# A change to a kernel

A Trainium2 kernel in raw Bass. Each change is traced through the code before it is run; then its result is given, and at the end why.

## The inputs

From the reference program:

~~~python
D_MODEL = 1024
BATCH = 1
SEQ = 256
DEPTH = 1
CHUNK = 64
HEAD_DIM = 64
N_RWKV_HEADS = 8
N_FOX_HEADS = 8
D_RWKV = N_RWKV_HEADS * HEAD_DIM
D_FOX = N_FOX_HEADS * HEAD_DIM
D_MIX = D_RWKV + D_FOX
DECAY_LORA = 64
AAA_LORA = 64
GATE_LORA = 128
R_OFF = 0
K_OFF = D_RWKV
V_OFF = 2 * D_RWKV
WD_OFF = 3 * D_RWKV
AD_OFF = WD_OFF + DECAY_LORA
GD_OFF = AD_OFF + AAA_LORA
RWKV_COLS = GD_OFF + GATE_LORA
FOX_COLS = 4 * D_FOX + N_FOX_HEADS
D_IN = RWKV_COLS + FOX_COLS
Q_BLOCK = 128
N_EXPERTS = 32
TOP_K = 4
D_EXPERT = D_MODEL
SWIGLU_ALPHA = 1.702
SWIGLU_LIMIT = 7.0
EXPERT_BLOCK = 256
NORM_EPS = 1e-6
GN_EPS = 64e-5
N_MOD = 6
kernel_name = 'hybrid_rwkv7_fox_moe_adaln_block'
_drawn_inputs = setup_inputs
def setup_inputs(seed: int = 0):
    key = jax.random.key(seed)
    ks = jax.random.split(key, 32)
    f32 = jnp.float32
    L = DEPTH
    nrm = lambda k, shape, s: jax.random.normal(k, shape, f32) * s
    gain = lambda k, shape: 1.0 + 0.05 * jax.random.normal(k, shape, f32)
    return {
        'x': nrm(ks[0], (BATCH, SEQ, D_MODEL), 1.0),
        'c': nrm(ks[1], (BATCH, D_MODEL), 1.0),
        'w_ada': nrm(ks[2], (L, D_MODEL, N_MOD * D_MODEL), D_MODEL ** -0.5),
        'b_ada': nrm(ks[3], (L, N_MOD * D_MODEL), 0.02),
        'norm1_g': gain(ks[4], (L, D_MODEL)),
        'w_in': nrm(ks[5], (L, D_MODEL, D_IN), D_MODEL ** -0.5),
        'mu_shift': jax.random.uniform(ks[6], (L, RWKV_COLS), f32),
        'w0': jax.random.uniform(ks[7], (L, D_RWKV), f32, -6.0, -1.0),
        'w2': nrm(ks[8], (L, DECAY_LORA, D_RWKV), 0.5 * DECAY_LORA ** -0.5),
        'a0': nrm(ks[9], (L, D_RWKV), 0.5),
        'a2': nrm(ks[10], (L, AAA_LORA, D_RWKV), AAA_LORA ** -0.5),
        'g2': nrm(ks[11], (L, GATE_LORA, D_RWKV), GATE_LORA ** -0.5),
        'k_k': 0.85 + nrm(ks[12], (L, D_RWKV), 0.05),
        'k_a': gain(ks[13], (L, D_RWKV)),
        'r_k': nrm(ks[14], (L, N_RWKV_HEADS, HEAD_DIM), 0.1),
        'gn_w': gain(ks[15], (L, D_RWKV)),
        'gn_b': nrm(ks[16], (L, D_RWKV), 0.02),
        'b_f': jax.random.uniform(ks[17], (L, N_FOX_HEADS), f32, 1.0, 5.0),
        'q_norm_g': gain(ks[18], (L, HEAD_DIM)),
        'k_norm_g': gain(ks[19], (L, HEAD_DIM)),
        'o_norm_g': gain(ks[20], (L, HEAD_DIM)),
        'w_out': nrm(ks[21], (L, D_MIX, D_MODEL), D_MIX ** -0.5),
        'norm2_g': gain(ks[22], (L, D_MODEL)),
        'w_router': nrm(ks[23], (L, D_MODEL, N_EXPERTS), D_MODEL ** -0.5),
        'b_router': nrm(ks[24], (L, N_EXPERTS), 0.01),
        'w_gate_up': nrm(ks[25], (L, N_EXPERTS, D_MODEL, 2 * D_EXPERT), D_MODEL ** -0.5),
        'b_gate_up': nrm(ks[26], (L, N_EXPERTS, 2 * D_EXPERT), 0.02),
        'w_down': nrm(ks[27], (L, N_EXPERTS, D_EXPERT, D_MODEL), D_EXPERT ** -0.5),
        'b_down': nrm(ks[28], (L, N_EXPERTS, D_MODEL), 0.02),
        'final_g': gain(ks[29], (D_MODEL,)),
    }
def setup_inputs(seed=0):
    import zlib
    import numpy as np
    out = dict(_drawn_inputs(seed))
    spreads = {}
    factors = {'gn_w': 2.972,
     'gn_b': 4.077,
     'q_norm_g': 4.365,
     'k_norm_g': 4.3,
     'b_router': 3.106,
     'b_gate_up': 6.822,
     'b_down': 8.0}
    for name, (base, spread) in spreads.items():
        noise = np.random.default_rng([zlib.crc32(name.encode()), seed]).standard_normal(out[name].shape)
        drawn = base * np.exp(spread * noise) if base else spread * noise
        out[name] = jnp.asarray(drawn.astype(out[name].dtype))
    for name, factor in factors.items():
        out[name] = (out[name] * factor).astype(out[name].dtype)
    return out
~~~

## The kernel

This version passes the check below. Parts that the changes do not touch are left out, as marked.

~~~python
import concourse.bass as bass
from concourse import mybir
from contextlib import ExitStack
F32 = mybir.dt.float32
F32R = mybir.dt.float32r
I32 = mybir.dt.int32
I8 = mybir.dt.int8
U32 = mybir.dt.uint32
ALU = mybir.AluOpType
ACT = mybir.ActivationFunctionType
AX = mybir.AxisListType
P = 128
D = 1024
KT = D // P
T = 256
TT = T // P
HD = 64
NH = 8
NF = NH * HD // P
# ... lines 20 to 22 left out
NU = NH * TT
# ... lines 24 to 27 left out
NQ = D // CT
# ... lines 29 to 32 left out
NADA = 6 * D // NC
NROWS = NADA - 4
NIN = 8
NOUT = D // NC
# ... lines 37 to 45 left out
NORM_EPS = 1e-6
# ... lines 47 to 50 left out
ROWS = [('c', 8), ('norm1_g', 8), ('mu_shift', 14), ('w0', 4), ('a0', 4), ('k_k', 4), ('k_a', 4),
        ('r_k', 4), ('gn_w', 4), ('gn_b', 4), ('q_norm_g', 1), ('k_norm_g', 1), ('o_norm_g', 1),
# ... lines 53 to 57 left out
def build(nc, x, c, w_ada, b_ada, norm1_g, w_in, mu_shift, w0, w2, a0, a2, g2, k_k, k_a, r_k, gn_w,
# ... lines 59 to 61 left out
    with ctx:
        sems = {}
        def S(name):
            if name not in sems:
                sems[name] = ctx.enter_context(nc.semaphore(name))
            return sems[name]
# ... lines 68 to 79 left out
        both = Region((nc.sbuf_base + 63) // 64 * 64)
# ... lines 81 to 111 left out
        x_sb = at_slot(4, "x_sb", [P, TT, D])
# ... lines 113 to 120 left out
        pf = at_slot(12, "pf", [P, 16, T])
# ... lines 122 to 124 left out
        fvt = at_slot(16, "fvt", [P, TT, NH * HD])
# ... lines 126 to 129 left out
        mix_f = at_slot(18, "mix_f", [P, NF, T])
# ... lines 131 to 135 left out
        g_f = at_slot(19, "g_f", [P, NF, T])
# ... lines 137 to 153 left out
        osq = at_slot(10, "osq", [P, NF, T])
        qkinv = at_slot(11, "qkinv", [P, 2 * T])
        oinv = at_slot(11, "oinv", [P, T], off=2048)
        yinv = at_slot(11, "yinv", [P, T], off=3072)
# ... lines 158 to 176 left out
        fz = tail("fz", [NH, T])
        ncum = tail("ncum", [NH, T])
# ... lines 179 to 181 left out
        xsq = at_slot(8, "xsq", [P, TT, D])
# ... lines 183 to 186 left out
        bfc = tail("bfc", [NH, 1])
# ... lines 188 to 195 left out
        Z1 = at_slot(3, "Z1", [P, NF, HD])
        ysq = at_slot(22, "ysq", [P, NF, T])
        mix_r = at_slot(23, "mix_r", [P, NF, T])
        yT = at_slot(21, "yT", [P, NF, T])
        x1 = at_slot(4, "x1", [P, TT, D])
        gate1 = at_slot(6, "gate1", [P, D])
        shift2 = at_slot(7, "shift2", [P, D])
        scale2 = at_slot(8, "scale2", [P, D])
        n2g = at_slot(9, "n2g", [P, D])
        h2 = at_slot(10, "h2", [P, TT, D])
        h2T = at_slot(12, "h2T", [P, KT, T])
        bgu = at_slot(14, "bgu", [NE, 2 * D])
        wr = at_slot(0, "wr", [P, KT, NE])
        bdn = at_slot(1, "bdn", [P, D])
# ... lines 210 to 236 left out
        x1q = at_slot(22, "x1q", [P, D])
        yo = at_slot(4, "yo", [P, TT, D])
        yq = at_slot(6, "yq", [P, D])
        ss3 = at_slot(7, "ss3", [P, 2])
        rs3 = at_slot(7, "rs3", [P, 2], off=64)
        mod_d = nc.dram_tensor("mod_rows", [4 * D], F32, kind="Internal").ap()
        x1_d = nc.dram_tensor("x1_rows", [T, D], F32, kind="Internal").ap()
        bank = [ctx.enter_context(nc.psum_tensor(f"bank{i}", [P, NC], F32)) for i in range(8)]
# ... lines 245 to 251 left out
        where = {u: n for n, u in enumerate(stream)}
# ... lines 253 to 256 left out
        place_of = {m: n for n, m in enumerate(ORDER)}
# ... lines 258 to 275 left out
        odd = [at_slot(n, f"odd{u}", [P, 2 * D]) for u, n in enumerate(ODD)]
# ... lines 277 to 285 left out
        x1e, gate2, fg = last[:, 0:2 * D], last[:, 2 * D:3 * D], last[:, 3 * D:4 * D]
# ... lines 287 to 291 left out
        def colof(name, i=0, n=1):
            return colv[:, ROW[name] + i:ROW[name] + i + n]
        block = ctx.enter_context(nc.Block())
        @block.sync
        def _(sp):
            sp.dma_start(x_sb[:, :, :], x[0].rearrange("(t p) n -> p t n", p=P)).then_inc(S("x_in"), 16)
            for n, (kind, j) in enumerate(stream):
# ... lines 299 to 316 left out
            for u, n in enumerate(ODD):
# ... lines 318 to 340 left out
            sp.dma_start(gate2, mod_d[3 * D:4 * D].partition_broadcast(P)).then_inc(S("end_in"), 16)
            sp.dma_start(fg, final_g.partition_broadcast(P)).then_inc(S("end_in"), 16)
# ... lines 343 to 346 left out
        def _(pool):
            made = [0]
            def step(ins):
                made[0] += 1
                ins.then_inc(S("pool_step"), 1)
                pool.wait_ge(S("pool_step"), made[0])
# ... lines 353 to 374 left out
            g.tensor_tensor(center[:, :], center[:, :], ident[:, :], ALU.add).then_inc(S("consts"), 1)
            step(g.memset(lev[:, :, :], 0))
            step(g.memset(levT[:, :, :], 0))
            for n, m in enumerate(LEVELS):
                nb = P // (2 * m)
                for t, half, lo_, hi_ in ((lev, 0, m, 2 * m - 1), (levT, 1, 0, m - 1)):
                    v = t[:, n, :].rearrange("p (b w) -> p b w", w=2 * m)[:, :, half * m:half * m + m]
                    step(g.memset(v, 1))
                    keep(v, [[-2 * m, nb], [0, m]], -lo_, 1)
                    keep(v, [[2 * m, nb], [0, m]], hi_, -1)
            for half in range(2):
                rows = slice(half * HD, half * HD + HD)
                step(g.tensor_copy(levd[rows, :, :], lev[rows, 0:len(LEVELS) - 1, rows]))
                step(g.tensor_copy(levdT[rows, :, :], levT[rows, 0:len(LEVELS) - 1, rows]))
            g.iota(slots[:, :], pattern=[[1, CAP]], base=1, channel_multiplier=0,
                   allow_small_or_imprecise_dtypes=True).then_inc(S("consts"), 1)
            g.memset(LR[:, :, :, :], 0.0).then_inc(S("LR_zero"), 1)
# ... lines 392 to 404 stand in the diff
            pool.wait_ge(S("mixf_ready"), 1)
            pool.dma_start(bgu[:, :], b_gate_up[0]).then_inc(S("late2_in"), 16)
            step(g.memset(stri[:, :], 1.0))
            keep(stri[:, :], [[1, P]], -1, -1)
            g.iota(iota_e[:, :], pattern=[[1, NE]], base=0, channel_multiplier=0,
                   allow_small_or_imprecise_dtypes=True).then_inc(S("late_consts"), 1)
            step(g.iota(least[:, :], pattern=[[CAP, MAXB]], base=0, channel_multiplier=0,
                        allow_small_or_imprecise_dtypes=True))
            g.memset(least[:, 0:1], -1.0).then_inc(S("late_consts"), 1)
            g.iota(iota_p[:, :], pattern=[[0, 1]], base=-1, channel_multiplier=1,
                   allow_small_or_imprecise_dtypes=True).then_inc(S("late_consts"), 1)
            pool.wait_ge(S("x1_ready"), 4)
            pool.dma_start(x1_d.rearrange("(t p) n -> p t n", p=P), x1[:, :, :]).then_inc(S("x1_out"), 16)
            pool.wait_ge(S("x1_out"), 16)
            def weigh(i):
                e_i = pool.value_load(items[0:1, bass.ds(i + 1, 1)], min_val=0, max_val=NE - 1)
                pool.wait_ge(S("onehot_ready"), i + 1)
                if not isinstance(i, int):
                    pool.wait_ge(S("st_mm"), i)
                for t in range(TT):
                    ins = g.tensor_tensor(gatehot[:, t, :, :], onehot[:, t, :].unsqueeze(1).to_broadcast([P, CT, CAP]),
                                          gates[:, t, bass.ds(e_i, 1)].unsqueeze(2).to_broadcast([P, CT, CAP]),
                                          ALU.mult)
                ins.then_inc(S("gatehot_ready"), 1)
# ... lines 429 to 431 left out
            weigh(0)
            with pool.Fori(1, n_it) as i:
                weigh(i)
        @block.scalar
        def _(act_e):
            a = nc.scalar
            nrows = 0
            for name, src in (('c', c[0]), ('norm1_g', norm1_g[0]), ('mu_shift', mu_shift[0]), ('w0', w0[0]),
                              ('a0', a0[0]), ('k_k', k_k[0]), ('k_a', k_a[0]), ('gn_w', gn_w[0]),
                              ('gn_b', gn_b[0]), ('b_ada', b_ada[0, 0:2 * D])):
# ... lines 442 to 465 left out
            a.activation(csil[:, :], colof('c', 0, 8), ACT.Sigmoid).then_inc(S("csig"), 1)
            act_e.wait_ge(S("ada_used"), 4)
            a.activation(first4[:, :], bank[4][:, :], ACT.Copy).then_inc(S("quarters_ready"), 1)
            act_e.wait_ge(S("modc_ready"), 1)
            for k in range(4):
                act_e.wait_ge(S("xnT"), k // 2 + 1)
                a.activation(hT[:, k, :], bank[k // 2][:, (k % 2) * T:(k % 2) * T + T], ACT.Identity,
                             bias=modc[:, k:k + 1], scale=modc[:, 8 + k:9 + k]).then_inc(S("hT_ready"), 1)
            def take_tile(n):
                m = ORDER[n]
                act_e.wait_ge(S("p_mm"), n + 1)
                if m < RT:
                    i = a.activation(pz[:, m, 1:T + 1], bank[n % 2][:, 0:T], ACT.Copy)
                elif m < INT - 1:
                    i = a.activation(pf[:, m - RT, :], bank[n % 2][:, 0:T], ACT.Copy)
                else:
                    act_e.wait_ge(S("bf_in"), 16)
                    i = a.activation(fz[:, :], bank[n % 2][0:NH, 0:T], ACT.Identity, bias=bfc[:, 0:1])
                i.then_inc(S("p_ev"), 1)
            def take_lora(q):
                act_e.wait_ge(S("lora_mm"), q + 1)
                for t in range(2):
                    m = 2 * (q % 2) + t
                    src = bank[5 + q % 3][:, t * T:(t + 1) * T]
                    if q < 2:
                        i = a.activation(logd[:, m, :], src, ACT.Sigmoid, bias=colof('w0', m))
                    elif q < 4:
                        i = a.activation(a_f[:, m, :], src, ACT.Sigmoid, bias=colof('a0', m))
                    else:
                        i = a.activation(g_f[:, m, :], src, ACT.Copy)
                i.then_inc(S("lora_ev"), 1)
            def root(t, cols, k):
                act_e.wait_ge(S("hms"), k)
                a.activation(t[:, 0:cols], t[:, 0:cols], ACT.Sqrt).then_inc(S("hrms"), 1)
# ... lines 500 to 503 left out
            a.activation(loraa[HD:P, 0, :], lora[HD:P, 0, :], ACT.Copy)
# ... lines 505 to 513 left out
            a.activation(e_b[:, :, :], dtmp[:, :, :], ACT.Exp, scale=-1.0).then_inc(S("exps"), 1)
# ... lines 515 to 520 left out
            a.activation(logd[:, :, P:T], dtmp[:, :, P:T], ACT.Exp, scale=-1.0).then_inc(S("exps"), 1)
            for n in range(8, 12):
                take_tile(n)
            root(kinv, T, 1)
# ... lines 525 to 527 left out
            act_e.dma_start(brows[:, :], b_ada[0, 2 * D:].rearrange("(r n) -> r n", n=NC)).then_inc(S("brows_in"), 16)
            def take_tm(n):
# ... lines 530 to 532 left out
                a.activation(dst, bank[b][:, :], ACT.Copy).then_inc(S("tm_ev"), 1)
# ... lines 534 to 542 left out
            for cc in range(TT):
                act_e.wait_ge(S("mv_mm"), cc + 1)
                a.activation(MV[:, cc, :], bank[2 + cc][:, :], ACT.Copy).then_inc(S("mv_ev"), 1)
            take_tile(23)
            root(qkinv, 2 * T, 2)
            def take_x(s):
# ... lines 549 to 552 left out
                a.activation(XT_[rows, s % 2, :], bank[4][rows, :], ACT.Copy).then_inc(S("x_ev"), 1)
# ... lines 554 to 564 left out
            a.activation(pf[:, 12:16, :], pf[:, 12:16, :], ACT.Sigmoid).then_inc(S("ogate"), 1)
            def soften(h):
                act_e.wait_ge(S("smax"), h + 1)
                for t in range(TT):
                    cols = slice(0, P) if t == 0 else slice(P, 3 * P)
                    i = a.activation(pr[:, h % 2, cols], pr[:, h % 2, cols], ACT.Exp,
                                     bias=rmax[:, h % 2, t:t + 1], accum_out=rsum[:, h % 2, t:t + 1])
                i.then_inc(S("sexp"), 1)
            def take_prT(h):
                act_e.wait_ge(S("pr_T"), h + 1)
                if h >= 2:
                    act_e.wait_ge(S("o_mm"), h - 1)
                a.activation(prT[:, h % 2, :], bank[5][:, 0:3 * P], ACT.Copy).then_inc(S("prT_ready"), 1)
            for h in range(4):
                take_x(8 + h)
                soften(h)
                if h:
                    take_prT(h - 1)
            soften(4)
            act_e.wait_ge(S("ada_used"), NADA)
            a.activation(last8[:, :], bank[3][:, :], ACT.Copy).then_inc(S("quarters_ready"), 1)
            take_prT(3)
# ... lines 587 to 624 stand in the diff
                if t:
                    act_e.wait_ge(S("ss_ready"), TT + t)
                a.activation(x1q[:, :], x1[:, t, :], ACT.Square, accum_out=ss2[:, t:t + 1])\
                 .then_inc(S("ss_ready"), 1)
                act_e.wait_ge(S("ms_ready"), 2 + t)
                a.activation(rs2[:, t:t + 1], ss2[:, t:t + 1], ACT.Sqrt).then_inc(S("rms_ready"), 1)
                if t == 0:
                    for n in range(2):
                        act_e.wait_ge(S("h2_T"), n + 1)
                        a.activation(h2T[:, 4 * n:4 * n + 4, 0:P], bank[n][:, :].rearrange("p (k t) -> p k t", k=4),
                                     ACT.Copy).then_inc(S("h2T_ready"), 1)
            for n in range(2):
                act_e.wait_ge(S("h2_T"), n + 3)
                a.activation(h2T[:, 4 * n:4 * n + 4, P:T], bank[2 + n][:, :].rearrange("p (k t) -> p k t", k=4),
                             ACT.Copy).then_inc(S("h2T_ready"), 1)
# ... lines 640 to 642 left out
            a.activation(gT[:, :], bank[3][:, 0:T], ACT.Copy).then_inc(S("gT_ready"), 1)
            def take_y(i):
# ... lines 645 to 647 left out
                a.activation(evy[:, :], bank[1][:, 0:NQ], ACT.Copy).then_inc(S("y_ev"), 1)
            def take_gu(i):
# ... lines 650 to 652 left out
                a.activation(evg[:, :], bank[0][:, :], ACT.Copy).then_inc(S("gu_ev"), 1)
            def take_xg(i):
                act_e.wait_ge(S("xg_mm"), i + 1)
                a.activation(xg[:, :], bank[3][:, 0:NQ], ACT.Copy).then_inc(S("xg_ready"), 1)
            def take_xT(i):
                act_e.wait_ge(S("xT_mm"), i + 1)
                a.activation(xT[:, :, :, :].rearrange("p b q c -> p (b q c)"), bank[3][:, 0:T], ACT.Copy)\
                 .then_inc(S("xT_ready"), 1)
            def take_scat(i):
                act_e.wait_ge(S("st_mm"), i + 1)
                act_e.wait_ge(S("scattered"), i + 1)
                a.activation(scat[:, :], bank[3][:, T:2 * T], ACT.Copy).then_inc(S("scat_ready"), 1)
            def sigmoid(i):
                act_e.wait_ge(S("gate_ready"), i + 1)
                a.activation(sig[:, :, :, :], gated[:, :, :, :], ACT.Sigmoid, scale=ALPHA).then_inc(S("sig_ready"), 1)
# ... lines 668 to 695 left out
        def _(dve):
            v = nc.vector
            made = [0]
            def step(ins):
                made[0] += 1
                ins.then_inc(S("dve_step"), 1)
                dve.wait_ge(S("dve_step"), made[0])
            def ts(out_, in_, s1, s2, op0, op1=None):
                return v.tensor_scalar(out_, in_, s1, s2, op0, op1) if op1 is not None \
                    else v.tensor_scalar(out_, in_, s1, None, op0)
            def stt(out_, in0, s, in1, op0, op1):
                return v.scalar_tensor_tensor(out=out_, in0=in0, scalar=s, in1=in1, op0=op0, op1=op1)
# ... lines 708 to 712 left out
            step(ts(colof('q_norm_g'), colof('q_norm_g'), HD ** -0.5, None, ALU.mult))
            dve.wait_ge(S("ss_ready"), TT)
            ts(ss[:, :], ss[:, :], 1.0 / D, NORM_EPS, ALU.mult, ALU.add).then_inc(S("ms_ready"), 1)
            dve.wait_ge(S("rms_ready"), 1)
            step(v.reciprocal(rs[:, :], rs[:, :]))
            for t in range(TT):
                ts(x_sb[:, t, :], x_sb[:, t, :], rs[:, t:t + 1], None, ALU.mult).then_inc(S("xn_ready"), 1)
            dve.wait_ge(S("csig"), 1)
            dve.wait_ge(S("consts"), 2)
            tt(csw[:, :, CAP - 1], csil[:, :], colof('c', 0, 8), ALU.mult).then_inc(S("csw_ready"), 1)
            v.tensor_reduce(sumsel[:, :], ident[:, :].rearrange("p (q c) -> p c q", q=CT)[:, 0:NROWS, :], AX.X,
                            ALU.add).then_inc(S("csw_ready"), 1)
# ... lines 725 to 728 left out
            step(tt(modc[:, :].rearrange("p (j s) -> p j s", s=4), bank[6][:, 0:16].rearrange("p (s j) -> p j s", j=4),
                    colof('b_ada', 0, 16).rearrange("p (j s) -> p j s", s=4), ALU.add))
            step(stt(modc[:, 8:16], modc[:, 8:16], 1.0, colof('norm1_g', 0, 8), ALU.add, ALU.mult))
            v.memset(ss[:, :], 0.0).then_inc(S("modc_ready"), 1)
            for k in range(4, KT):
                dve.wait_ge(S("xnT"), k // 2 + 1)
                ts(hT[:, k, :], bank[k // 2][:, (k % 2) * T:(k % 2) * T + T], modc[:, 8 + k:9 + k], modc[:, k:k + 1], ALU.mult, ALU.add)\
                    .then_inc(S("hT_rest"), 1)
            def shift(n, j):
# ... lines 738 to 743 left out
                for t, m in enumerate(tiles):
                    i = stt(dst[:, t, :], dtmp[:, t, :], colof('mu_shift', m), pz[:, m, 1:T + 1],
                            ALU.mult, ALU.add)
                i.then_inc(S("shifted"), 1)
                dve.wait_ge(S("shifted"), n + 1)
            def inverse(t, cols, k):
                dve.wait_ge(S("hrms"), k)
                step(v.reciprocal(t[:, 0:cols], t[:, 0:cols]))
                v.memset(rinv[:, 0, 0:1], 0.0).then_inc(S("inv_ready"), 1)
            def pairs_of(b):
                return bank[b][:, :].rearrange("p (m t) -> p m t", m=2)
# ... lines 755 to 757 left out
            step(ts(logd[:, :, :], logd[:, :, :], -EXPM05, None, ALU.mult))
            for m in range(NF):
                for cc in range(TT):
                    i = v.tensor_tensor_scan(cum[:, m, cc * P:(cc + 1) * P],
                                             ones[:, 0:P], logd[:, m, cc * P:(cc + 1) * P], 0.0,
                                             ALU.mult, ALU.add)
# ... lines 764 to 777 left out
            for m in range(NF):
                i = ts(kk_f[:, m, :], k_f[:, m, :], colof('k_k', m), None, ALU.mult)
# ... lines 780 to 782 left out
            for m in range(NF):
                i = ts(dtmp[:, m, :], a_f[:, m, :], -1.0, colof('k_a', m), ALU.add, ALU.mult)
            step(i)
            step(stt(k_f[:, :, :], dtmp[:, :, :], 1.0, k_f[:, :, :], ALU.add, ALU.mult))
            dve.wait_ge(S("sums_mm"), 1)
            ts(kinv[:, :], bank[2][:, 0:T], 1e-24, None, ALU.max).then_inc(S("hms"), 1)
            shift(2, 0)
            inverse(kinv, T, 1)
            for m in range(NF):
                i = stt(dtmp[:, m, :], r_f[:, m, :], colof('r_k', m), k_f[:, m, :], ALU.mult, ALU.mult)
            i.then_inc(S("pairs_ready"), 1)
            dve.wait_ge(S("sums_mm"), 3)
            for t in range(2):
                i = tt(kk_f[:, t::2, :], kk_f[:, t::2, :], pairs_of(2 + t), ALU.mult)
            step(i)
            step(tt(b_f_[:, :, :], kk_f[:, :, :], a_f[:, :, :], ALU.mult))
            dve.wait_ge(S("sums_mm"), 5)
# ... lines 800 to 805 left out
            stt(nBr[:, :, :, :].rearrange("p m c t -> p (m c t)"), b_f_[:, :, :].rearrange("p m t -> p (m t)"), -1.0,
                e_b[:, :, :].rearrange("p m t -> p (m t)"), ALU.mult, ALU.mult)
            tt(Kr[:, :, :, :], k_c, e_bc, ALU.mult).then_inc(S("A_ready"), 1)
            for t in range(2):
                tt(bonus[:, 2 * t:2 * t + 2, :], pairs_of(5 + t), v_f[:, 2 * t:2 * t + 2, :], ALU.mult)\
# ... lines 811 to 815 left out
            stt(nBb[:, :, :], b_f_[:, :, 0:P], -1.0, logd[:, :, P:T], ALU.mult, ALU.mult)\
# ... lines 817 to 828 left out
            tt(qsq[:, :, :], pf[:, 0:4, :], pf[:, 0:4, :], ALU.mult).then_inc(S("pairs_ready"), 1)
            tt(ksq[:, :, :], pf[:, 4:8, :], pf[:, 4:8, :], ALU.mult).then_inc(S("pairs_ready"), 1)
# ... lines 831 to 843 left out
            dve.wait_ge(S("sums_mm"), 7)
            ts(qkinv[:, :], bank[5][:, :], 1.0 / HD, NORM_EPS, ALU.mult, ALU.add).then_inc(S("hms"), 1)
            inverse(qkinv, 2 * T, 2)
# ... lines 847 to 858 left out
            def norm_qk(n, name):
                w = pf[:, 4 * n:4 * n + 4, :]
                dve.wait_ge(S("sums_mm"), 9 + 2 * n)
                for t in range(2):
                    i = stt(w[:, t::2, :], w[:, t::2, :], colof(name), pairs_of(2 + t), ALU.mult, ALU.mult)
# ... lines 864 to 870 left out
            step(ts(ncum[:, :], fz[:, :], -1.0, None, ALU.mult))
# ... lines 872 to 874 left out
            step(stt(fz[:, :], fz[:, :], 0.0, ncum[:, :], ALU.min, ALU.subtract))
            v.tensor_tensor_scan(ncum[:, :], ones[0:NH, 0:1].to_broadcast([NH, T]), fz[:, :], 0.0,
# ... lines 877 to 879 left out
            for m in range(NF):
                i = stt(bonus[:, m, :], bonus[:, m, :], colof('gn_b', m), g_f[:, m, :], ALU.add, ALU.mult)
            step(i)
            def weigh(h):
                dve.wait_ge(S("s_mm"), h + 1)
                if h >= 2:
                    dve.wait_ge(S("pr_T"), h - 1)
                p_h = pr[:, h % 2, :]
                b = bank[h % 2]
                tt(p_h[:, 0:P], b[:, 0:P], causal[:, :], ALU.add)
                tt(p_h[:, 2 * P:3 * P], b[:, 2 * P:3 * P], causal[:, :], ALU.add)
                v.tensor_copy(p_h[:, P:2 * P], b[:, P:2 * P]).then_inc(S("s_ev"), 1)
                dve.wait_ge(S("s_ev"), h + 1)
                v.tensor_reduce(rmax[:, h % 2, 0:1], p_h[:, 0:P], AX.X, ALU.max)
                step(v.tensor_reduce(rmax[:, h % 2, 1:2], p_h[:, P:3 * P], AX.X, ALU.max))
                ts(rmax[:, h % 2, :], rmax[:, h % 2, :], -1.0, None, ALU.mult).then_inc(S("smax"), 1)
            def normalize(h):
                p_h = pr[:, h % 2, :]
                dve.wait_ge(S("sexp"), h + 1)
                step(v.reciprocal(rinv[:, h % 2, :], rsum[:, h % 2, :]))
                ts(p_h[:, 0:P], p_h[:, 0:P], rinv[:, h % 2, 0:1], None, ALU.mult)
# ... lines 901 to 942 stand in the diff
            i.then_inc(S("mixf_ready"), 1)
            dve.wait_ge(S("late_in"), 16 * 5)
            step(stt(scale2[:, :], scale2[:, :], 1.0, n2g[:, :], ALU.add, ALU.mult))
            def add_mix(n):
                t, j = n // 2, n % 2
                cols = slice(j * NC, (j + 1) * NC)
                dve.wait_ge(S("wo_mm"), n + 1)
                step(tt(xtmp[:, j, :], bank[WO_BANK[n]][:, :], gate1[:, cols], ALU.mult))
                tt(x1[:, t, cols], x1[:, t, cols], xtmp[:, j, :], ALU.add).then_inc(S("x1_ready"), 1)
            def scale_rows(t):
                dve.wait_ge(S("x1_ready"), 2 * t + 2)
                step(tt(h2[:, t, :], x1[:, t, :], scale2[:, :], ALU.mult))
                dve.wait_ge(S("ss_ready"), TT + 1 + t)
                ts(ss2[:, t:t + 1], ss2[:, t:t + 1], 1.0 / D, NORM_EPS, ALU.mult, ALU.add).then_inc(S("ms_ready"), 1)
                dve.wait_ge(S("rms_ready"), 2 + t)
                step(v.reciprocal(rs2[:, t:t + 1], rs2[:, t:t + 1]))
            def shift_rows(t):
                stt(h2[:, t, :], h2[:, t, :], rs2[:, t:t + 1], shift2[:, :], ALU.mult, ALU.add)\
# ... lines 961 to 971 left out
            for j in range(4):
                i = ts(biasT[:, :, :, j].rearrange("p e b -> p b e"), bT[:, 4 * j:4 * j + 4, :], float(j // 2),
                       None, ALU.add)
# ... lines 975 to 978 left out
            step(tt(logits[:, :, :], bank[6][:, 0:TT * NE].rearrange("p (t e) -> p t e", t=TT),
                    brt[:, :].unsqueeze(1).to_broadcast([P, TT, NE]), ALU.add))
# ... lines 981 to 993 left out
            v.tensor_reduce(sel[:, :, :], gk[:, :, :, :].rearrange("p t k e -> p t e k"), AX.X, ALU.add)\
                .then_inc(S("sel_ready"), 1)
            dve.wait_ge(S("texp_ready"), 1)
            step(v.tensor_reduce(tsum[:, :], texp[:, :, :], AX.X, ALU.add))
# ... lines 998 to 1003 left out
            v.tensor_reduce(gates[:, :, :], gk[:, :, :, :].rearrange("p t k e -> p t e k"), AX.X, ALU.add)\
# ... lines 1005 to 1011 left out
            step(v.tensor_reduce(nblk[:, :], ge[:, :, :].rearrange("p j e -> p e j"), AX.X, ALU.add))
            step(v.tensor_tensor_scan(binc[:, :], ones[:, 0:NE], nblk[:, :], 0.0, ALU.mult, ALU.add))
            step(tt(bexc[:, :], binc[:, :], nblk[:, :], ALU.subtract))
            step(stt(pos[:, :, :], bexc[:, :].unsqueeze(1).to_broadcast([P, TT, NE]), float(CAP),
                     bank[2][:, 0:TT * NE].rearrange("p (t e) -> p t e", t=TT), ALU.mult, ALU.add))
            step(stt(pos[:, :, :], pos[:, :, :], 1.0, sel[:, :, :], ALU.add, ALU.mult))
            for t in range(TT):
                i = ts(onehot[:, t, :], slots[:, :], pos[:, t, 0:1], None, ALU.is_equal)
            i.then_inc(S("onehot_ready"), 1)
            step(ts(icmp[:, :], binc[:, :], iota_p[:, 0:1], None, ALU.is_le))
            step(v.tensor_reduce(isum[:, :], icmp[:, :], AX.X, ALU.add))
            ts(isum[:, :], isum[:, :], float(NE - 1), None, ALU.min).then_inc(S("sel_ready"), 1)
            ts(last_item[:, :], binc[0:1, :], -1.0, None, ALU.add).then_inc(S("items_ready"), 1)
            ts(n_items[:, :], binc[0:1, NE - 1:NE].to_broadcast([1, 2]), float(-NE), None, ALU.add).then_inc(S("items_ready"), 1)
# ... lines 1026 to 1035 left out
                def step(self, name, ins):
                    self.at[name] = len(self.at) + 1
                    ins.then_inc(S("item_step"), 1)
                def wait(self, name):
                    dve.wait_ge(S("item_step"), self.i * K + self.at[name])
            def select(i):
                e_i = dve.value_load(items[0:1, bass.ds(i + 1, 1)], min_val=0, max_val=NE - 1)
                for t in range(TT):
                    ins = ts(onehot[:, t, :], slots[:, :], pos[:, t, bass.ds(e_i, 1)], None, ALU.is_equal)
                ins.then_inc(S("onehot_ready"), 1)
            def pick_tokens(i, body):
                body.step("slots", ts(slots[:, :], slots[:, :], float(CAP), None, ALU.add))
# ... lines 1048 to 1056 left out
            def join(i, body):
                dve.wait_ge(S("turned"), i + 1)
                body.wait("bias")
                body.step("gate", tt(gated[:, :, :, :], turned[:, :, 0:2, :],
                                     bias_i[:, :, 0:2].unsqueeze(3).to_broadcast([P, 4, 2, CAP]), ALU.add))
                tt(ups[:, :, :, :], turned[:, :, 2:4, :],
                   bias_i[:, :, 2:4].unsqueeze(3).to_broadcast([P, 4, 2, CAP]), ALU.add).then_inc(S("tr_ev"), 1)
            def act(i, body):
                body.wait("gate")
                ts(gated[:, :, :, :], gated[:, :, :, :], LIMIT, None, ALU.min).then_inc(S("gate_ready"), 1)
                dve.wait_ge(S("tr_ev"), i + 2)
                body.step("clip", ts(ups[:, :, :, :], ups[:, :, :, :], 1.0 - LIMIT, 1.0 + LIMIT, ALU.max, ALU.min))
# ... lines 1069 to 1087 left out
            for t in range(TT):
# ... lines 1089 to 1092 left out
                tt(yo[:, t, :], yo[:, t, :], x1e[:, t * D:(t + 1) * D], ALU.add).then_inc(S("xo_ready"), 1)
            dve.wait_ge(S("ss_ready"), 3 * TT)
            ts(ss3[:, :], ss3[:, :], 1.0 / D, NORM_EPS, ALU.mult, ALU.add).then_inc(S("ms_ready"), 1)
            dve.wait_ge(S("rms_ready"), 4)
            step(v.reciprocal(rs3[:, :], rs3[:, :]))
            for t in range(TT):
                stt(yo[:, t, :], yo[:, t, :], rs3[:, t:t + 1], fg, ALU.mult, ALU.mult).then_inc(S("out_ready"), 1)
        @block.tensor
        def _(pe):
# ... lines 1102 to 1105 left out
            def ada_rows(j, row, first, last_, b=4):
                n = where[('ada', j)]
                pe.wait_ge(*loaded(n))
                for half in range(2):
                    for q in range(CT):
                        k = CT * half + q
                        i = mm(bank[b][q * CAP:(q + 1) * CAP, :], csw[:, k, CAP - 1 - row:2 * CAP - 1 - row],
# ... lines 1113 to 1129 left out
            def project(n):
# ... lines 1131 to 1135 left out
                w = P if m < INT - 1 else NH
                for n_k, k in enumerate((0, 1, 4, 5, 2, 3, 6, 7)):
# ... lines 1138 to 1144 left out
            def head_sums(src, b, at=0):
                for m in range(NF):
                    i = mm(bank[b][m * CAP:(m + 1) * CAP, at:at + T], hsum[:, :], src[:, m, :], start=True, stop=True)
                i.then_inc(S("sums_mm"), 1)
            sent = [0]
            def back_heads(src, at, banks, before):
                for half in range(2):
                    for t in range(2):
                        m = 2 * half + t
                        rows = slice(m * CAP, (m + 1) * CAP)
                        i = mm(bank[banks[t]][:, half * T:half * T + T], hback[rows, :], src[rows, at:at + T],
                               start=True, stop=True)
                    i.then_inc(S("sums_mm"), 1)
                    if half == 0:
                        pe.wait_ge(S("sums_mm"), before + 1)
# ... lines 1160 to 1181 left out
            head_sums(b_f_, 2)
# ... lines 1183 to 1185 left out
            pe.wait_ge(S("inv_ready"), 1)
            pe.wait_ge(S("hback_ready"), 1)
            back_heads(kinv, 0, (2, 3), 1)
# ... lines 1189 to 1192 left out
            for t in range(2):
                mm(bank[5 + t][:, :], blk[:, :], dtmp[:, 2 * t:2 * t + 2, :].rearrange("p m t -> p (m t)"),
                   start=True, stop=True).then_inc(S("sums_mm"), 1)
            for n in range(15, 19):
                project(n)
            def build_lr(us):
                pe.wait_ge(S("A_ready"), 1)
                for u in us:
                    cc, (m, rows) = u // NH, tile_of(u % NH)
# ... lines 1202 to 1209 left out
            def turn_tm(n):
                src, b = ((v_f[:, :, 0:P], 2), (v_f[:, :, P:T], 3), (A0, 2), (Kb, 3), (nBb, 2), (pf[:, 8:12, 0:P], 2),
                          (pf[:, 8:12, P:T], 3))[n]
# ... lines 1213 to 1233 left out
            for u in range(NU):
                cc, h = u // NH, u % NH
                i = mm(bank[2 + cc][:, h * HD:(h + 1) * HD], LR[:, u, 2, :], Vt[:, cc, h * HD:(h + 1) * HD],
                       start=True, stop=True)
                if h == NH - 1:
# ... lines 1239 to 1247 left out
            head_sums(qsq, 5)
            head_sums(ksq, 5, T)
# ... lines 1250 to 1285 left out
            pe.wait_ge(S("inv_ready"), 2)
            pe.wait_ge(S("mv_ev"), TT)
            back_heads(qkinv, 0, (2, 3), 7)
# ... lines 1289 to 1292 left out
            back_heads(qkinv, T, (2, 3), 9)
# ... lines 1294 to 1311 left out
            def scores(h):
                m, rows = tile_of(h)
                if h >= 2:
                    pe.wait_ge(S("s_ev"), h - 1)
                else:
                    pe.wait_ge(S("ncum_ready"), 1)
                for t in range(TT):
                    n = (t + 1) * P
                    o = bank[h % 2][:, t * P:t * P + n]
                    mm(o, pf[rows, m, t * P:(t + 1) * P], pf[rows, 4 + m, 0:n], start=True, stop=False)
                    i = mm(o, ident[0:NH, h:h + 1].to_broadcast([NH, P]), ncum[:, 0:n], start=False, stop=True)
                i.then_inc(S("s_mm"), 1)
            def turn_probs(h):
                pe.wait_ge(S("pr_ready"), h + 1)
                if h:
                    pe.wait_ge(S("prT_ready"), h)
                for b in range(3):
                    i = tr(bank[5][:, b * P:(b + 1) * P], pr[:, h % 2, b * P:(b + 1) * P], ident[:, :])
                i.then_inc(S("pr_T"), 1)
            def attend(h):
                m, rows = tile_of(h)
                pe.wait_ge(S("prT_ready"), h + 1)
                vcols = slice(h * HD, (h + 1) * HD)
                o = bank[2 + m // 2][rows, (m % 2) * T:(m % 2) * T + T]
                mm(o[:, 0:P], fvt[:, 0, vcols], prT[:, h % 2, 0:P], start=True, stop=True)
                mm(o[:, P:T], fvt[:, 0, vcols], prT[:, h % 2, P:2 * P], start=True, stop=False)
                mm(o[:, P:T], fvt[:, 1, vcols], prT[:, h % 2, 2 * P:3 * P], start=False, stop=True)\
                    .then_inc(S("o_mm"), 1)
            def apply_t(n):
                cc, rhs, b = ((0, MV[:, 0, :], 4), (1, MV[:, 1, :], 6), (1, A0t[:, :], 7))[n]
                for h in range(NH):
                    cols = slice(h * HD, (h + 1) * HD)
                    mm(bank[b][0:HD, cols], TdT[0:HD, cc * NH + h, :], rhs[0:HD, cols], start=True, stop=True)
                    i = mm(bank[b][HD:P, cols], Toff[:, cc * NH + h, :], rhs[0:HD, cols], start=h == 0, stop=False)
                i.then_inc(S("tx_half"), 1)
            def apply_rest(n):
                cc, rhs, b = ((0, MV[:, 0, :], 4), (1, MV[:, 1, :], 6), (1, A0t[:, :], 7))[n]
                pe.wait_ge(S("tx_half"), n + 1)
                for h in range(NH):
                    cols = slice(h * HD, (h + 1) * HD)
                    i = mm(bank[b][HD:P, cols], TdT[HD:P, cc * NH + h, :], rhs[HD:P, cols], start=False, stop=h == NH - 1)
                i.then_inc(S("tx_mm"), 1)
            def outputs(u, last_):
                cc, h = u // NH, u % NH
# ... lines 1356 to 1359 left out
                return mm(o, TMV[:, cc, vcols], LR[:, u, 1, :], start=False, stop=last_)
            scores(0)
            late_rows((0,))
            for h in range(1, 5):
                level_t(6 + h)
                level_x(7 + h)
                late_rows((2 * h - 1, 2 * h) if h < 4 else (7,))
                scores(h)
                turn_probs(h - 1)
                if h >= 2:
                    attend(h - 2)
            level_t(11)
            pe.wait_ge(S("T_up"), 2 + STEPS)
            for n in range(3):
# ... lines 1374 to 1386 stand in the diff
                vcols = slice(h * HD, (h + 1) * HD)
                o = bank[4][rows, m * HD:(m + 1) * HD]
                mm(o, Kbt[:, vcols], Vt[:, 0, vcols], start=True, stop=False)
                i = mm(o, nBbt[:, vcols], TMV[:, 0, vcols], start=False, stop=True)
            i.then_inc(S("z_mm"), 1)
            pe.wait_ge(S("tx_ev"), 3)
            for h in range(NH):
                m, rows = tile_of(h)
# ... lines 1395 to 1413 stand in the diff
                o = bank[(7, 4)[m // 2]][rows, (m % 2) * T + P:(m % 2) * T + T]
# ... lines 1415 to 1435 stand in the diff
                for k in range(4):
                    src = (mix_r, mix_f)[part][:, k, t * P:(t + 1) * P]
                    i = mm(bank[WO_BANK[n]][:, :], src, raw[:, slot_of(where[('out', j)]), 4 * part + k, :],
# ... lines 1439 to 1448 stand in the diff
            pe.wait_ge(S("x1_ready"), 2)
            for s in range(16):
                i = tr(bank[7][:, s * NE:(s + 1) * NE], bgu[:, pairs(s % 4, s // 4 * NC)], ident[0:NE, 0:NE])
            i.then_inc(S("bias_T"), 1)
            for t in range(TT):
                pe.wait_ge(S("h2_ready"), t + 1)
                for n in range(2):
                    for k in range(4):
                        i = tr(bank[2 * t + n][:, k * P:(k + 1) * P], h2[:, t, (4 * n + k) * P:(4 * n + k + 1) * P],
                               ident[:, :])
                    i.then_inc(S("h2_T"), 1)
                for k in range(KT):
                    if k % 4 == 0:
                        pe.wait_ge(S("h2T_ready"), 2 * t + k // 4 + 1)
# ... lines 1463 to 1518 left out
            def down(i, e):
                pe.wait_ge(S("aT_ready"), i + 2)
                pe.wait_ge(S("y_ev"), i + 2)
                for u in range(4):
                    pe.wait_ge(S(f"dn_loaded{u}"), 16 * (e + 1))
                    for k in (2 * u, 2 * u + 1):
                        for j in range(CT):
                            at = (k % 2) * D + j * NQ
# ... lines 1527 to 1579 left out
def kernel(**inputs):
# ... lines 1581 to 1589 left out
    args.append(nc.dram_tensor("out", (1, T, D), F32, kind="ExternalOutput").ap())
# ... lines 1591 to 1593 left out
_INS = ['x', 'c', 'w_ada', 'b_ada', 'norm1_g', 'w_in', 'mu_shift', 'w0', 'w2', 'a0', 'a2', 'g2', 'k_k', 'k_a',
        'r_k', 'gn_w', 'gn_b', 'b_f', 'q_norm_g', 'k_norm_g', 'o_norm_g', 'w_out', 'norm2_g', 'w_router',
        'b_router', 'w_gate_up', 'b_gate_up', 'w_down', 'b_down', 'final_g']
~~~

## The check

Each version is built for the chip and then run in the instruction-level simulator with its race detector on. The run must end, and the outputs must be finite and agree with the reference within bounds. A version can fail by a data race, a semaphore race, a deadlock, NaN or inf, wrong values, a read of memory that it has not written, or a refusal by the build. The simulator fills memory that was never written with NaN and refuses most reads of bytes that still belong to an earlier tile.

## Change 1, to the kernel above

~~~diff
--- before.py
+++ after.py
@@ -392,13 +392,14 @@
             for t in (Td, TdT):
                 g.tensor_copy(t[:, :, :], identd[:, :].unsqueeze(1).to_broadcast([P, NU, BLK])).then_inc(S("T_ident"), 1)
             pool.wait_ge(S("y_mm"), 3)
-            pool.wait_ge(S("mod_out"), 16)
             pool.dma_start(x1[:, :, :], x[0].rearrange("(t p) n -> p t n", p=P)).then_inc(S("late_in"), 16)
-            for n, t in enumerate((gate1, shift2, scale2)):
-                pool.dma_start(t[:, :], mod_d[n * D:(n + 1) * D].partition_broadcast(P))\
-                    .then_inc(S("late_in"), 16)
             pool.dma_start(n2g[:, :], norm2_g[0].partition_broadcast(P)).then_inc(S("late_in"), 16)
             pool.dma_start(wr[:, :, :], wview(w_router[0])).then_inc(S("late2_in"), 16)
+            pool.wait_ge(S("mod_out"), 16)
+            for n, t in enumerate((gate1, scale2, shift2)):
+                row = (0, 2, 1)[n]
+                pool.dma_start(t[:, :], mod_d[row * D:(row + 1) * D].partition_broadcast(P))\
+                    .then_inc(S("late_in"), 16)
             for q in range(CT):
                 pool.dma_start(bdn[q * NE:(q + 1) * NE, :], b_down[0]).then_inc(S("late2_in"), 16)
             pool.dma_start(brt[:, :], b_router[0].partition_broadcast(P)).then_inc(S("late2_in"), 16)
@@ -587,38 +588,33 @@
             for n, (dst, b) in enumerate(((TMV[:, 0, :], 4), (TMV[:, 1, :], 6), (TA[:, :], 7))):
                 act_e.wait_ge(S("tx_mm"), n + 1)
                 a.activation(dst, bank[b][:, :], ACT.Copy).then_inc(S("tx_ev"), 1)
-            soften(5)
-            take_prT(4)
-            act_e.wait_ge(S("z_mm"), 1)
-            a.activation(Z1[:, :, :], bank[4][:, 0:T].rearrange("p (m v) -> p m v", m=NF), ACT.Copy)\
-             .then_inc(S("z_ev"), 1)
             act_e.wait_ge(S("mod_mm"), 1)
             a.activation(mrows[:, :], bank[3][0:NROWS, :], ACT.Copy).then_inc(S("mrows_ready"), 1)
             act_e.wait_ge(S("mrows_ready"), 1)
             act_e.dma_start(mod_d.rearrange("(r n) -> r n", n=NC), mrows[:, :]).then_inc(S("mod_out"), 16)
-            soften(6)
-            take_prT(5)
-            soften(7)
-            take_prT(6)
+            take_prT(4)
+            soften(5)
+            act_e.wait_ge(S("z_mm"), 1)
+            a.activation(Z1[:, :, :], bank[4][:, 0:T].rearrange("p (m v) -> p m v", m=NF), ACT.Copy)\
+             .then_inc(S("z_ev"), 1)
             for t in range(2):
                 act_e.wait_ge(S("y_mm"), 2 + t)
                 a.activation(yT[:, 2 * t:2 * t + 2, :], bank[(7, 4)[t]][:, :].rearrange("p (m t) -> p m t", m=2),
                              ACT.Copy).then_inc(S("yT_ready"), 1)
-            take_prT(7)
+            take_prT(5)
+            soften(6)
             for t in range(2):
                 act_e.wait_ge(S("sums_mm"), 12 + t)
                 src = bank[(7, 4)[t]][:, :].rearrange("p (m t) -> p m t", m=2)
                 a.activation(ysq[:, 2 * t:2 * t + 2, :], src, ACT.Square).then_inc(S("ysq_ready"), 1)
-            for m in range(NF):
-                act_e.wait_ge(S("sums_mm"), 13)
-                i = a.activation(yT[:, m, :], bank[(7, 4)[m // 2]][:, (m % 2) * T:(m % 2) * T + T], ACT.Copy,
-                                 scale=colof('gn_w', m))
-            i.then_inc(S("yc_ready"), 1)
+            root(yinv, T, 3)
+            take_prT(6)
+            soften(7)
+            take_prT(7)
             act_e.wait_ge(S("o_mm"), NH)
             for t in range(2):
                 a.activation(osq[:, 2 * t:2 * t + 2, :], bank[2 + t][:, :].rearrange("p (m t) -> p m t", m=2),
                              ACT.Square).then_inc(S("osq"), 1)
-            root(yinv, T, 3)
             root(oinv, T, 4)
             for t in range(TT):
                 act_e.wait_ge(S("x1_ready"), 2 * t + 2)
@@ -901,42 +897,48 @@
                 ts(p_h[:, P:3 * P], p_h[:, P:3 * P], rinv[:, h % 2, 1:2], None, ALU.mult)\
                     .then_inc(S("pr_ready"), 1)
             for h in range(4):
-                weigh(h)
                 if h:
                     normalize(h - 1)
+                weigh(h)
                 update(7 + h)
+            normalize(3)
             weigh(4)
-            normalize(3)
             update(11)
             dve.wait_ge(S("ogate"), 1)
             step(ts(pf[:, 12:16, :], pf[:, 12:16, :], colof('o_norm_g'), None, ALU.mult))
+            normalize(4)
             weigh(5)
-            normalize(4)
             dve.wait_ge(S("q_mm"), 1)
             tt(QT[:, :, :], bank[6][:, :].rearrange("p (m t) -> p m t", m=NF), R0[:, :, :], ALU.add)\
                 .then_inc(S("QT_ready"), 1)
+            normalize(5)
             weigh(6)
-            normalize(5)
-            weigh(7)
+            dve.wait_ge(S("sums_mm"), 13)
+            for m in range(NF):
+                dve.wait_ge(S("ysq_ready"), m // 2 + 1)
+                i = stt(yT[:, m, :], bank[(7, 4)[m // 2]][:, (m % 2) * T:(m % 2) * T + T], colof('gn_w', m), g_f[:, m, :],
+                        ALU.mult, ALU.mult)
+            step(i)
             normalize(6)
-            normalize(7)
-            dve.wait_ge(S("yc_ready"), 1)
             dve.wait_ge(S("sums_mm"), 14)
             ts(yinv[:, :], bank[6][:, 0:T], 1.0 / HD, GN_EPS, ALU.mult, ALU.add).then_inc(S("hms"), 1)
-            step(tt(yT[:, :, :], yT[:, :, :], g_f[:, :, :], ALU.mult))
-            dve.wait_ge(S("sums_mm"), 15)
-            ts(oinv[:, :], bank[5][:, 0:T], 1.0 / HD, NORM_EPS, ALU.mult, ALU.add).then_inc(S("hms"), 1)
             inverse(yinv, T, 3)
-            inverse(oinv, T, 4)
-            dve.wait_ge(S("mod_out"), 16)
-            for t in range(2):
-                i = tt(mix_f[:, 2 * t:2 * t + 2, :], pairs_of(2 + t), pf[:, 12 + 2 * t:14 + 2 * t, :], ALU.mult)
-            step(i)
-            dve.wait_ge(S("sums_mm"), 17)
+            weigh(7)
+            dve.wait_ge(S("sums_mm"), 16)
             for t in range(2):
                 i = tt(yT[:, t::2, :], yT[:, t::2, :], pairs_of((6, 0)[t]), ALU.mult)
             step(i)
             tt(mix_r[:, :, :], yT[:, :, :], bonus[:, :, :], ALU.add).then_inc(S("mixr_ready"), 1)
+            normalize(7)
+            dve.wait_ge(S("mod_out"), 16)
+            for t in range(2):
+                dve.wait_ge(S("osq"), t + 1)
+                tt(mix_f[:, 2 * t:2 * t + 2, :], pairs_of(2 + t), pf[:, 12 + 2 * t:14 + 2 * t, :], ALU.mult)\
+                    .then_inc(S("og_ready"), 1)
+            dve.wait_ge(S("sums_mm"), 17)
+            ts(oinv[:, :], bank[5][:, 0:T], 1.0 / HD, NORM_EPS, ALU.mult, ALU.add).then_inc(S("hms"), 1)
+            inverse(oinv, T, 4)
+            dve.wait_ge(S("og_ready"), 2)
             dve.wait_ge(S("sums_mm"), 19)
             for t in range(2):
                 i = tt(mix_f[:, t::2, :], mix_f[:, t::2, :], pairs_of((1, 5)[t]), ALU.mult)
@@ -1374,13 +1376,13 @@
                 apply_t(n)
             for n in range(3):
                 apply_rest(n)
-            attend(3)
-            scores(5)
             pe.wait_ge(S("quarters_ready"), 2)
             pe.wait_ge(S("brows_in"), 16)
             mm(bank[3][0:NROWS, :], sumsel[:, :], last8[:, :], start=True, stop=False)
             mm(bank[3][0:NROWS, :], ident[0:NROWS, 0:NROWS], brows[:, :], start=False, stop=True).then_inc(S("mod_mm"), 1)
+            attend(3)
             turn_probs(4)
+            scores(5)
             pe.wait_ge(S("tx_ev"), 1)
             for h in range(NH):
                 m, rows = tile_of(h)
@@ -1395,19 +1397,12 @@
                 i = mm(bank[6][rows, m * P:(m + 1) * P], TA[:, h * HD:(h + 1) * HD], LR[:, NH + h, 1, :],
                        start=True, stop=True)
             i.then_inc(S("q_mm"), 1)
-            scores(6)
-            pe.wait_ge(S("mrows_ready"), 1)
-            attend(4)
-            turn_probs(5)
             pe.wait_ge(S("z_ev"), 1)
             for u in range(NH):
                 i = outputs(u, True)
             i.then_inc(S("y_mm"), 1)
             for u in range(NH, NU):
                 outputs(u, False)
-            scores(7)
-            attend(5)
-            turn_probs(6)
             pe.wait_ge(S("QT_ready"), 1)
             for u in range(NH, NU):
                 m, rows = tile_of(u % NH)
@@ -1415,21 +1410,22 @@
                 i = mm(o, Z1[rows, m, :], QT[rows, m, :], start=False, stop=m % 2 == 1)
                 if u % 4 == 3:
                     i.then_inc(S("y_mm"), 1)
-            attend(6)
-            turn_probs(7)
+            pe.wait_ge(S("mrows_ready"), 1)
+            attend(4)
+            turn_probs(5)
+            scores(6)
             for t in range(2):
                 pe.wait_ge(S("yT_ready"), 1 + t)
                 mm(bank[(7, 4)[t]][:, :], center[:, :], yT[:, 2 * t:2 * t + 2, :].rearrange("p m t -> p (m t)"),
                    start=True, stop=True).then_inc(S("sums_mm"), 1)
-            attend(7)
             pe.wait_ge(S("ysq_ready"), 2)
             head_sums(ysq, 6)
-            pe.wait_ge(S("osq"), 2)
-            head_sums(osq, 5)
+            scores(7)
+            attend(5)
+            turn_probs(6)
             pe.wait_ge(S("inv_ready"), 3)
-            back_heads(yinv, 0, (6, 0), 15)
-            pe.wait_ge(S("inv_ready"), 4)
-            back_heads(oinv, 0, (1, 5), 17)
+            back_heads(yinv, 0, (6, 0), 14)
+            attend(6)
             def mix_out(n, part):
                 t, j = n // 2, n % 2
                 pe.wait_ge(*loaded(where[('out', j)]))
@@ -1439,10 +1435,18 @@
                            start=part == 0 and k == 0, stop=part == 1 and k == 3)
                 return i
             pe.wait_ge(S("mixr_ready"), 1)
-            for n in range(4):
-                if n == 2:
-                    pe.wait_ge(S("mixf_ready"), 1)
-                mix_out(n, 0)
+            mix_out(0, 0)
+            turn_probs(7)
+            attend(7)
+            mix_out(1, 0)
+            pe.wait_ge(S("osq"), 2)
+            head_sums(osq, 5)
+            pe.wait_ge(S("og_ready"), 2)
+            mix_out(2, 0)
+            pe.wait_ge(S("inv_ready"), 4)
+            back_heads(oinv, 0, (1, 5), 17)
+            mix_out(3, 0)
+            pe.wait_ge(S("mixf_ready"), 1)
             for n in range(4):
                 mix_out(n, 1).then_inc(S("wo_mm"), 1)
             pe.wait_ge(S("late2_in"), 16 * 7)
~~~

### Trace

1. Hunks in order.
- Pool: `x1` (slots 4, 5), `n2g` (slot 9) and `wr` (slot 0) loads now precede `wait_ge(S("mod_out"), 16)`. The three `mod_d` rows follow it as gate1, scale2, shift2.
- ACT: the `mrows` copy and its DMA come first, then `take_prT`/`soften` interleave with Z1, yT and ysq. The `yc_ready` scaling pass goes, and `root(yinv)` moves ahead of `take_prT(6)`.
- DVE: `normalize(h-1)` precedes `weigh(h)`; yT is formed by one `stt` from banks 7 and 4; yinv work precedes `weigh(7)`; mix_f follows `osq`; `og_ready` is new.
- PE: `mod_mm` precedes `attend(3)`; attention work moves after the y matmuls; yinv sums go before osq; `mix_out(n, 0)` is spread out.

2. Pool counts and rows. `row = (0, 2, 1)[n]` with (gate1, scale2, shift2) gives gate1 row 0, scale2 row 2, shift2 row 1, as before. `late_in` gets 1 + 1 + 3 = 5 increments of 16, and DVE waits for `16 * 5`. `late2_in` gets wr, four bdn, brt and bgu, 7 in all, matching `16 * 7`.

3. Does anything still read mrows when x1, n2g or wr land without `mod_out`? The reader is the ACT DMA into mod_d. The mrows address line is left out. DVE retains `wait_ge(S("mod_out"), 16)` directly before it writes mix_f, which fits mrows sharing slot 18, not slots 0, 4, 5 or 9. The mod_d readers themselves remain behind `mod_out`. No printed overlap.

4. `y_mm` >= 3 now means less. Formerly `turn_probs(6)` preceded it, so weigh(7) had finished. Now heads 6 and 7 are still to be scored. Their scores read pf (slots 12 to 15), ncum (tail) and ident; attend reads fvt (slot 16) and prT. None of the printed ones lies in slots 0, 1 or 4 to 9. The places of `causal`, pr and prT are left out; pr and prT were already live after the old y_mm 3, causal is not covered by that argument. No fault is shown by the printed lines.

5. Deadlock through the loop. h=0: weigh(0), update(7). h=1: normalize(0) needs sexp 1; ACT gives it after take_x(8), which needs PE level_x(8), and DVE has already passed update(7). weigh(1) needs s_mm 2, and scores(1) follows level_x(8). h=3: normalize(2) needs sexp 3, after take_x(10) and take_prT(0), take_prT(1); PE has issued turn_probs(1) with pr_ready 2. Then normalize(3) needs soften(3) after take_x(11), with update(10) already done. The left-out bodies of the level and update helpers are not changed.

6. Middle. PE: mod_mm needs quarters_ready 2, which ACT gives after soften(4); attend(3) needs prT_ready 4 from take_prT(3); turn_probs(4) needs pr_ready 5, from normalize(4); scores(5) needs s_ev 4. ACT: tx copies, mrows, take_prT(4) with pr_T 5 and o_mm 3, soften(5) with smax 6 from weigh(5), then z_mm. DVE: weigh(5) has s_mm 6 and pr_T 4, then q_mm, QT. PE continues past z_ev and QT_ready to y_mm 3, attend(4), turn_probs(5) with pr_ready 6, scores(6) with s_ev 5. No cycle.

7. End. ACT: yT copies, take_prT(5) with pr_T 6 and o_mm 4, soften(6) with smax 7 from weigh(6), Squares on sums_mm 12 and 13. DVE: sums_mm 13, ysq_ready, normalize(6) with sexp 7, sums_mm 14, hms 3; ACT root gives hrms 3, then inv_ready 3. PE meanwhile: scores(7) with s_ev 6, attend(5), turn_probs(6) with pr_ready 7. weigh(7) needs s_mm 8 and pr_T 6, both issued before PE waits on inv_ready 3. Then sums 16, mixr_ready, and normalize(7) with sexp 8 from soften(7). PE attend(6) needs prT_ready 7, from take_prT(6) after root(yinv). turn_probs(7), take_prT(7), attend(7), o_mm 8, osq 2 follow in turn, and the ring stays open.

8. `sums_mm` values. The last q/k back_heads starts at 9 and ends at 11. Centre: 12, 13. ysq: 14. `back_heads(yinv, 0, (6, 0), 14)` makes 15, 16, waiting for 15 between its halves. osq: 17. `back_heads(oinv, 0, (1, 5), 17)` makes 18, 19. DVE waits 13, 14, 16, 17, 19: each matches its producer. hms and hrms take yinv as 3 and oinv as 4 on both sides.

9. Do ACT and DVE meet in banks 7 and 4? The Trainium skill's PSUM page says two engines in one bank and quadrant collide even when both read. The new stt waits `ysq_ready` 1 for m 0, 1 (bank 7) and 2 for m 2, 3 (bank 4), so each ACT Square has finished. Likewise mix_f waits `osq` t+1: DVE reads bank 2 while ACT may read bank 3. Separate banks in both cases.

10. Other banks. Bank 3: mod_mm writes after last8 was copied; attend(4), the first head with m=2 if two heads share a tile, waits `mrows_ready`. Bank 6: QT_ready precedes head_sums(ysq); inv_ready 3 follows DVE's read of it. Bank 0: back_heads overwrites scores(6), whose readers in weigh(6) precede inverse on DVE. Bank 5: `osq` comes after ACT's take_prT(7), and inv_ready 4 after DVE's read of the osq sums. Bank 1: weigh(7) precedes mixr_ready. All fenced.

11. mix_out early. WO_BANK is left out and unchanged. Banks 7, 4, 6 and 0 are free at mixr_ready, and banks 2 and 3 after `og_ready` 2, which guards mix_out(2, 0). If n=2 or 3 used bank 1 or 5 there would be a conflict with oinv, but the printed lines do not say so; h2T evacuation and the bias transposes fit banks outside that pair. Part 1 still waits mixf_ready, so mix_f is complete.

12. yT values and hazards. stt gives bank * gn_w * g_f, equal to the former two products. It has one PSUM tensor, one SBUF tensor and a [P, 1] scalar: the PSUM page allows at most one PSUM tensor input. yT is overwritten only after sums_mm 13, when both centre matmuls have read it. `step(i)` covers the later read.

13. rinv: inverse ends with `v.memset(rinv[:, 0, 0:1], 0.0)`. For yinv it now falls between normalize(6) and normalize(7). normalize(6) used column pair 0 before it, with `inverse`'s own step between; normalize(7) writes and reads pair 1. Would it spoil head 7? It does not touch that pair. rsum and rmax: weigh(h+2) follows normalize(h), which waited sexp h+1, so soften(h) has finished reading.

14. Removed waits: `yc_ready` has no printed waiter left; its job passes to sums_mm 13, ysq_ready and step. mix_f's own read-back is covered by `wait_ge(S("og_ready"), 2)`. ysq (slot 22) and mix_r (slot 23) are written earlier than before, and the previous holders of those slots are left out.

15. Weighing: no printed line fails. The riskiest new access is DVE reading banks 7 and 4 beside ACT's Square, closed by `dve.wait_ge(S("ysq_ready"), m // 2 + 1)`. What remains is a race through an unseen slot or WO_BANK entry, made possible by the weaker y_mm 3 and the earlier mix_r. A pass is forecast.

Verdict before the run: it passes the check (chance of passing: 77 in 100).

### Result

The version passed the check. It also gave the right result on a Trainium2 chip.

## Why change 1 passed

A near version failed with a data race:

~~~text
PsumBankConflict: PSUM bank conflict (core 0): DVE READ(bank7) and the earlier Activation READ(bank7) both use PSUM bank 7, partitions 0-31, and nothing orders them: the earlier instruction is Activation instruction #139 and engine DVE is only synchronized with Activation instructions through #135.
Prior Instruction I-1073 : ACT Activation wait:S[sums_mm]>=12 out=[dt.float32@ysq_156_set:[[1024, 128], [1, 512]]] in=[dt.float32@bank7_set:[[512, 128], [1, 512]], 0, 1, 0] func=ActivationFunctionType.Square  update:S[ysq_ready]++1
[cut]
~~~

From that version to this one:

~~~diff
--- before.py
+++ after.py
@@ -915,6 +915,6 @@
             weigh(6)
             dve.wait_ge(S("sums_mm"), 13)
-            dve.wait_ge(S("yT_ready"), 2)
             for m in range(NF):
+                dve.wait_ge(S("ysq_ready"), m // 2 + 1)
                 i = stt(yT[:, m, :], bank[(7, 4)[m // 2]][:, (m % 2) * T:(m % 2) * T + T], colof('gn_w', m), g_f[:, m, :],
                         ALU.mult, ALU.mult)
@@ -932,6 +932,6 @@
             normalize(7)
             dve.wait_ge(S("mod_out"), 16)
-            dve.wait_ge(S("o_mm"), NH)
             for t in range(2):
+                dve.wait_ge(S("osq"), t + 1)
                 tt(mix_f[:, 2 * t:2 * t + 2, :], pairs_of(2 + t), pf[:, 12 + 2 * t:14 + 2 * t, :], ALU.mult)\
                     .then_inc(S("og_ready"), 1)
~~~

The likeliest break is the new `stt` into yT. DVE reads bank 7 and then bank 4 directly, while ACT squares the same two banks into ysq. `sums_mm` 13 says only that both centre matmuls are done. The ACT Square of bank 7 starts on `sums_mm` 12, so it and the DVE read could overlap. `dve.wait_ge(S("ysq_ready"), m // 2 + 1)` closes this: m 0 and 1 need the Square of bank 7 finished, m 2 and 3 that of bank 4.

The near version waited on `yT_ready` 2 there. That count comes from the two yT copies, which ACT issues before `take_prT(5)`, `soften(6)` and the Squares. The message fits: DVE is synchronized only through Activation #135. One instruction of `take_prT(5)` and two of `soften(6)` lead to #139, the Square that waits `sums_mm` 12 and updates `ysq_ready`. The message names the DVE read only by bank 7; the `stt` at m 0 is likely.

The deciding rule, from the message and the PSUM page: two engines may not access one bank and quadrant at once, reads included. The kernel before the change was safe because ACT itself made both the Squares and the scaled yT in queue order, and DVE waited on `yc_ready`.

The trace in hindsight. The forecast was right. Step 9 decided it: it found the DVE and ACT reads of banks 7 and 4 and named `ysq_ready`, the wait the near version lacked.

Step 5 is false in one detail: "sexp 3, after take_x(10) and take_prT(0), take_prT(1)". In the ACT loop `soften(2)` comes before `take_prT(1)`, so sexp 3 follows only `take_prT(0)`. The loop still has no cycle.

Steps 3, 4, 11 and 14 rested on left-out slot addresses and WO_BANK entries. The clean run settles those doubts for the simulator, and the right result on the chip agrees.

To carry over. When a read of a PSUM bank moves to a second engine, check that it waits on the first engine's last access of that bank, even if that access is also a read. A count from the matmul whose output that access reads, or from an earlier evacuation by the first engine, does not cover it.
